# A change to a kernel

A Trainium2 kernel in Tile. Each change is traced through the code before it is run; then its result is given, and at the end why.

## The inputs

From the reference program:

~~~python
D_MODEL = 2048
BATCH = 1
SEQ = 256
DEPTH = 1
CTX_LEN = 256
GRID_W = 64
D_CONV = D_MODEL // 2
CONV_WIDTH = 31
CONV_PAD = (CONV_WIDTH - 1) // 2
D_HGRN = D_MODEL // 2
HGRN_HEAD_DIM = 128
HGRN_HEADS = D_HGRN // HGRN_HEAD_DIM
HGRN_CHUNK = 64
D_FF = 4 * D_MODEL
N_MOD = 6
EPS = 1e-6
D_IN = 5 * D_HGRN + 2 * D_CONV + 2 * D_MODEL
kernel_name = 'hybrid_conformer_hgrn2_diffusion_block'
_drawn_inputs = setup_inputs
def setup_inputs(seed: int = 0) -> dict:
    key = jax.random.key(seed)
    ks = jax.random.split(key, 24)
    f32 = jnp.float32
    def nrm(k, shape, scale):
        return jax.random.normal(k, shape, f32) * scale
    def gain(k, shape):
        return 1.0 + 0.05 * jax.random.normal(k, shape, f32)
    return {
        'x': nrm(ks[0], (BATCH, SEQ, D_MODEL), 1.0),
        'c': nrm(ks[1], (BATCH, D_MODEL), 1.0),
        'ctx': nrm(ks[2], (BATCH, CTX_LEN, D_MODEL), 1.0),
        'c_ctx': nrm(ks[3], (D_MODEL,), 1.0),
        'w_mod': nrm(ks[4], (DEPTH, D_MODEL, N_MOD * D_MODEL), 0.5 * D_MODEL ** -0.5),
        'b_mod': nrm(ks[5], (DEPTH, N_MOD * D_MODEL), 0.02),
        'norm_pre_mix': gain(ks[6], (DEPTH, D_MODEL)),
        'norm_post_mix': gain(ks[7], (DEPTH, D_MODEL)),
        'norm_pre_mlp': gain(ks[8], (DEPTH, D_MODEL)),
        'norm_post_mlp': gain(ks[9], (DEPTH, D_MODEL)),
        'w_in': nrm(ks[10], (DEPTH, D_MODEL, D_IN), D_MODEL ** -0.5),
        'conv_dw_w': nrm(ks[11], (DEPTH, CONV_WIDTH, D_CONV), CONV_WIDTH ** -0.5),
        'conv_dw_b': nrm(ks[12], (DEPTH, D_CONV), 0.02),
        'conv_ln_g': gain(ks[13], (DEPTH, D_CONV)),
        'conv_ln_b': nrm(ks[14], (DEPTH, D_CONV), 0.02),
        'conv_pw_w': nrm(ks[15], (DEPTH, D_CONV, D_MODEL), D_CONV ** -0.5),
        'hgrn_lb_logits': nrm(ks[16], (2, DEPTH + 1, D_HGRN), 0.5),
        'hgrn_norm_g': gain(ks[17], (DEPTH, D_HGRN)),
        'hgrn_out_w': nrm(ks[18], (DEPTH, D_HGRN, D_MODEL), D_HGRN ** -0.5),
        'w_out': nrm(ks[19], (DEPTH, D_MODEL, D_MODEL), D_MODEL ** -0.5),
        'mlp_w1': nrm(ks[20], (DEPTH, D_MODEL, D_FF), D_MODEL ** -0.5),
        'mlp_w2': nrm(ks[21], (DEPTH, D_FF, D_MODEL), D_FF ** -0.5),
    }
def setup_inputs(seed=0):
    import zlib
    import numpy as np
    out = dict(_drawn_inputs(seed))
    spreads = {}
    factors = {'ctx': 5.557,
     'c_ctx': 6.981,
     'norm_pre_mix': 3.022,
     'norm_post_mix': 3.584,
     'norm_pre_mlp': 3.554,
     'norm_post_mlp': 3.82,
     'conv_dw_b': 20.792,
     'conv_ln_g': 23.655,
     'conv_ln_b': 61.48,
     'hgrn_lb_logits': 6.371,
     'hgrn_norm_g': 5.442}
    for name, (base, spread) in spreads.items():
        noise = np.random.default_rng([zlib.crc32(name.encode()), seed]).standard_normal(out[name].shape)
        drawn = base * np.exp(spread * noise) if base else spread * noise
        out[name] = __import__('jax').numpy.asarray(drawn.astype(out[name].dtype))
    for name, factor in factors.items():
        out[name] = (out[name] * factor).astype(out[name].dtype)
    return out
~~~

## The kernel

This version passes the check below. Parts that the changes do not touch are left out, as marked.

~~~python
import collections
from contextlib import ExitStack
import numpy as np
import concourse.bass as bass
import concourse.tile as tile
from concourse import mybir
F32 = mybir.dt.float32
F32R = mybir.dt.float32r
I32 = mybir.dt.int32
U8 = mybir.dt.uint8
AF = mybir.ActivationFunctionType
ALU = mybir.AluOpType
P = 128
T = 256
# ... lines 15 to 46 left out
class Stream:
# ... lines 48 to 55 left out
    def add(self, ap, paged=False):
        self.items.append((ap, None, paged))
    def add_whole(self, ap, paged=False):
        self.items.append((ap, "whole", paged))
    def add_gemv(self, ap, fn):
        self.items.append((ap, fn, False))
    def fetch(self):
# ... lines 63 to 67 left out
            raw = kn.wp.tile([P, TW], F32, name="raw", tag="raw", bufs=RAWS)
        with ExitStack() as after:
            if kn.queued is not None and self.dma is not None:
                after.enter_context(kn.tc.issue_after(self.dma.ins))
            self.dma = kn.nc.sync.dma_start(raw, ap)
        self.raws.append(raw)
    def fetch_to(self, n):
        while len(self.raws) < n:
# ... lines 76 to 83 left out
    def prepare(self, behind=()):
# ... lines 85 to 87 left out
        raw = self.raws.popleft()
        kn = self.kn
        nc = kn.nc
        if fn is not None:
# ... lines 92 to 97 left out
            hi = kn.wp.tile([P, TW], F32R, name="whi", tag="whi", bufs=AHEAD)
            lo = kn.wp.tile([P, TW], F32R, name="wlo", tag="wlo", bufs=AHEAD)
        with ExitStack() as after:
# ... lines 101 to 103 left out
            kn.his.append(nc.scalar.activation(out=hi, in_=raw, func=AF.Copy))
            for ins in behind:
                after.enter_context(kn.tc.issue_after(ins.ins))
            kn.los.append(nc.vector.tensor_tensor(lo, raw, hi.bitcast(F32), op=ALU.subtract))
        self.ready.append((hi, lo))
    def next(self, ahead=AHEAD):
        while len(self.ready) < ahead and self.done < len(self.items):
            self.prepare()
        while ahead > 1 and self.done < len(self.items) and self.items[self.done][1] is not None:
            self.prepare()
        return self.ready.popleft()
class Kernel:
    def __init__(self, ctx, tc, a, out):
# ... lines 117 to 120 left out
        self.wp = ctx.enter_context(tc.tile_pool(name="wp", bufs=1))
        self.pg = ctx.enter_context(tc.tile_pool(name="pg", bufs=1))
        self.sp = ctx.enter_context(tc.tile_pool(name="sp", bufs=1))
        self.cp = ctx.enter_context(tc.tile_pool(name="cp", bufs=1))
        self.dr = ctx.enter_context(tc.tile_pool(name="dr", bufs=1, space=bass.MemoryType.DRAM))
        self.ps = ctx.enter_context(tc.tile_pool(name="ps", bufs=1, space=bass.MemoryType.PSUM))
# ... lines 127 to 131 left out
    def push(self, gen):
        self.bg.append(gen)
        return gen
    def pump(self, us):
        self.credit = max(self.credit, min(self.credit + us, 2.5))
        for gen in list(self.bg)[:LIVE]:
            while self.credit > 0:
# ... lines 139 to 141 left out
                except StopIteration:
                    self.bg.remove(gen)
                    break
                if cost is None:
                    break
                self.credit -= cost
    def finish(self, gen):
        while gen in self.bg:
# ... lines 150 to 152 left out
    def pe(self, fn, *args, **kw):
# ... lines 154 to 157 left out
        if self.queued is not None:
            self.queued.append(ins.ins)
# ... lines 160 to 162 left out
    def bank(self):
        return self.ps.tile([P, 512], F32, name="bank", tag="bank", bufs=8)
# ... lines 165 to 170 left out
    def at(self, pages, b, n=1):
# ... lines 172 to 182 left out
    def total(self, acc, out):
        t = self.small(T, "terms")
        self.nc.scalar.copy(out=t, in_=acc[:, T:])
# ... lines 186 to 197 left out
    def mm2(self, bank, w, x, ks, nk):
        nc = self.nc
        cut = lambda i: slice(i * P, (i + 1) * P)
        for i, k in enumerate(ks):
            nc.tensor.matmul(bank, w[0][:, cut(i)], x(k)[2], start=(k == 0), stop=False)
        for i, k in enumerate(ks):
            nc.tensor.matmul(bank[:, T:], w[1][:, cut(i)], x(k)[0], start=False, stop=(k == nk - 1))
# ... lines 205 to 209 left out
    def blocks(self, n, x, nk, evac, us, group=2, first=0):
        for b0 in range(first, first + n, group):
            accs = []
            for j in range(group):
                accs.append(self.bank())
# ... lines 215 to 221 left out
    def tokens(self, x, evac, us, end=False, nk=KT, groups=2, pairs=False, pre=None, halves=False, begin=None, turnwise=False, keep=False):
        order = [(tb, j) for j in range(2) for tb in range(2)] if pairs else [(tb, j) for tb in range(2) for j in range(2)]
        def banks(g):
            accs = [self.bank() for _ in range(4)]
            def part(w, k, tb, j):
                xh, xl = x(k)[:2]
                t, c = slice(tb * P, (tb + 1) * P), slice(j * 512, (j + 1) * 512)
                self.mm3r(accs[2 * tb + j], (xh[:, t], xl[:, t]), (w[0][:, c], w[1][:, c]), k == 0, k == (nk - END if end and g == groups - 1 and halves and (tb, j) == order[-1] else nk) - 1)
# ... lines 230 to 232 left out
        for g in range(groups if ahead else 0):
            self.room = not keep
            begun.append(banks(g))
            for k in range(ahead):
                if pre is not None:
# ... lines 238 to 242 left out
        for g in range(groups):
# ... lines 244 to 247 left out
            for k in range(ahead, n):
                self.room = not keep or not ahead and 4 <= k < 7
                if pre is not None:
# ... lines 251 to 256 left out
            if last and begin is not None:
# ... lines 258 to 274 left out
            for tb, j in order:
                if last and halves and (tb, j) == order[-1]:
                    accs[-1] = [accs[-1]]
                    for h in range(2):
                        accs[-1].append(self.bank()[:, :T])
# ... lines 280 to 284 left out
                    continue
# ... lines 286 to 309 left out
    def run(self):
# ... lines 311 to 318 left out
        nc.scalar.copy(out=self.ones_r, in_=self.ones)
# ... lines 320 to 369 left out
        for j in range(2):
            for b in range(32):
                gq.append((a["wmt"][j * 32 + b], lambda raw, j=j, b=b: self.dots(raw, j, b)))
        for i in range(2):
            for h in range(2):
                for k in range(KT):
                    gq.append((a["wm1"][(i * KT + k) * 2 + h], lambda raw, i=i, k=k, h=h: self.gemv(raw, i, k, h)))
# ... lines 377 to 435 left out
        for i in range(2):
            ps = self.bank()
            for n, k in enumerate(range(KP, KT)):
                self.pe(nc.tensor.transpose, out=ps[:, n * P:(n + 1) * P], in_=sc[:, i * KT + k:i * KT + k + 1].broadcast_to([P, P]), identity=v["ident"])
            nc.scalar.copy(out=srow[:, i * 512:(i + 1) * 512], in_=ps)
# ... lines 441 to 443 left out
        def turn_inputs():
            junk = [self.page(F32, "junk")[:, :TW] for i in range(2)]
            square = [None, None]
            for h in range(2):
                for i in range(2):
# ... lines 449 to 454 left out
                    for k in range(8 * h, 8 * h + 8, 2):
                        ps = self.bank()
# ... lines 457 to 465 left out
                        else:
                            with self.tc.issue_after(square[1].ins):
                                self.last = nc.scalar.copy(out=o, in_=pv)
# ... lines 469 to 471 left out
            ps = self.bank()
# ... lines 473 to 497 left out
        def forget():
            accs = [self.bank() for d in range(2)]
# ... lines 500 to 520 left out
        def modulate(k, ps, part):
            row = self.small(T, "row")
            with ExitStack() as after:
                for ins in self.last2[:1] if k else ():
                    after.enter_context(self.tc.issue_after(ins.ins))
                self.last = nc.scalar.copy(out=row, in_=ps)
            yield
            pt = self.bank()
# ... lines 529 to 531 left out
            with ExitStack() as after:
                if part is not None:
# ... lines 534 to 537 left out
            if part is not None:
                nc.vector.tensor_tensor(a_, a_, part[:, 0:2], op=ALU.add)
            self.scaled = nc.vector.tensor_scalar(out=Av[:, :, k], in0=a_, scalar1=bias1[:, k:k + 1], scalar2=v["g_pm"][:, k:k + 1], op0=ALU.add, op1=ALU.mult)
            if part is not None:
# ... lines 542 to 545 left out
            hp.append(self.page(F32R, f"h{k}"))
# ... lines 547 to 552 left out
            for i in range(2):
                hparts[i].append(hp[k][:, (1 - i) * 512:(2 - i) * 512])
            with ExitStack() as after:
                if self.last5 is not None:
# ... lines 557 to 575 left out
        def parts(q, *behind, lo=()):
            st.behind = [behind]
            st.prepare(lo)
            q.append(st.ready.popleft())
# ... lines 580 to 583 left out
        for k in range(KT):
            ps = self.bank()[:, :T]
            nk = KT if k < WHOLE else KP
            for t in range(nk // 4):
# ... lines 588 to 592 left out
                if k == 0 and t < nk // 4 - 1:
                    if t == 0:
                        idle = self.bank()
# ... lines 596 to 647 left out
        self.on = []
        self.osq = self.cp.tile([P, 2 * NH], F32, name="osq")
        self.ended = 0
        heads = []
        for h in range(NH):
            accs = []
            for d in range(2 * (h > 0)):
                accs.append(self.bank())
# ... lines 656 to 664 left out
            heads.append(self.push(self.head(h, e, self.vp[h // 4])))
# ... lines 666 to 699 left out
        for j in range(2):
            heads.append(self.push(self.readout(j)))
# ... lines 702 to 722 left out
        def turn_z():
            for k in range(0, KT, 2):
                ps = self.bank()
# ... lines 726 to 841 left out
        def up(q):
            def ev(tb, c, acc):
# ... lines 844 to 850 left out
                if (tb, c % 2) == (1, 1):
                    turns.setdefault(q, []).append(self.push(self.turn_hidden(hid, q, list(self.hidden))))
# ... lines 853 to 857 left out
        def down(q):
# ... lines 859 to 862 left out
            def ev(tb, c, acc):
                y = self.cut(y2, tb, c)
                if q == 0:
                    nc.scalar.copy(out=y, in_=acc)
# ... lines 867 to 889 left out
                for i in range(4):
                    x1, o = self.cut(xr, tb, i), self.out[tb * P:(tb + 1) * P, i * 512:(i + 1) * 512]
                    if end and i == 0:
                        halves = [(self.bank()[:, :T], slice(h * T, (h + 1) * T)) for h in range(2)]
                        for ps, s in halves:
# ... lines 895 to 898 left out
                        for ps, s in halves:
                            nc.tensor.matmul(ps, diag, self.cut(yp, tb, i)[:, s], start=False, stop=True)
                        for ps, s in halves:
                            nc.scalar.copy(out=x1[:, s], in_=ps)
                            nc.scalar.dma_start(o[:, s], x1[:, s])
                        continue
# ... lines 905 to 908 left out
            self.tokens(lambda k: (self.at(uh_, k), self.at(ul_, k)), ev, 1.4, end=q == 3, halves=q == 3, pre=pre, turnwise=True, keep=True)
# ... lines 910 to 912 left out
    def first_up(self, y, x, A, B, h2):
# ... lines 914 to 944 left out
        ps0 = self.bank()
# ... lines 946 to 948 left out
        accs = [[self.bank() for j in range(2)] for tb in range(2)]
# ... lines 950 to 967 left out
        ps1 = [self.bank()[:, :P] for j in range(2)]
# ... lines 969 to 977 left out
        ps2 = self.bank()
# ... lines 979 to 1007 left out
        for k in range(FIRST, KT):
            pair = 4 if k == FIRST else k + 2 if k % 2 == 0 else KT
            if pair < KT:
                ps = self.bank()
# ... lines 1012 to 1020 left out
            elif k < KT - 1:
# ... lines 1022 to 1045 left out
    def turn_hidden(self, hid, q, pages):
# ... lines 1047 to 1049 left out
        for tb in range(2):
            back.append(self.swapped(pages[tb]))
# ... lines 1052 to 1063 left out
    def warm(self, n=WARM):
        ps = self.bank()
# ... lines 1066 to 1096 left out
        nc.vector.scalar_tensor_tensor(raw, raw, 1.0, self.srow, op0=ALU.mult, op1=ALU.mult, accum_out=self.dot[:, 32 * j + b:32 * j + b + 1])
# ... lines 1098 to 1111 left out
            nc.scalar.activation(out=t, in_=s, func=AF.Sigmoid)
            nc.vector.tensor_tensor(s, s, t, op=ALU.mult)
        return row
    def gain_row(self, acc, i, h):
        nc = self.nc
        g, b = self.page(F32, "gain")[:, :TW], self.page(F32, "bias")[0:1, :TW]
        nc.gpsimd.dma_start(b, self.a["bgain"][2 * i + h:2 * i + h + 1, :])
        nc.gpsimd.dma_start(g, self.a["gain"][2 * i + h:2 * i + h + 1, :].partition_broadcast(P))
        yield None
        while not self.room:
            yield None
        nc.vector.tensor_tensor(acc[0:1, :], acc[0:1, :], b, op=ALU.add)
        parts = []
        for j in range(2):
            parts.append([self.sp.tile([P, 512], F32R, name="gpart", tag="t2", bufs=5) for i in range(2)])
            self.split(acc[:, j * 512:(j + 1) * 512], *parts[j])
            yield 1.2
        for _ in range(3 if i else 4):
            yield None
        row = self.grow[i, h] = self.page(F32, "gain_row")[:, :TW]
        banks = [self.bank() for _ in range(8 if i else 2)]
        for j in range(2):
            ps = banks[j]
            for n, w in enumerate(parts[j]):
                nc.tensor.matmul(ps, self.ones_r, w, start=(n == 0), stop=(n == 1))
            s = slice(j * 512, (j + 1) * 512)
            nc.vector.tensor_tensor(row[:, s], ps, g[:, s], op=ALU.mult)
            yield 0.6
    def values(self, ch, hx, tiles, begun=None):
        nc = self.nc
        accs = [self.bank() for _ in range(4)]
        for kq in range(begun is not None, 8):
            hi, lo = tiles()
            for k2 in range(2):
                k = 2 * kq + k2
                s = slice(k2 * 512, (k2 + 1) * 512)
                cuts = [(accs[2 * i + tb], slice(tb * P, (tb + 1) * P), *hx(i)(k)[:2]) for i in range(2) for tb in range(2)]
                first, last = k == 2 * (begun is not None), k == KT - 1
                def small_terms(o, t, xl):
                    self.pe(nc.tensor.matmul, o, xl[:, t], hi[:, s], start=False, stop=last)
                for o, t, xh, xl in cuts:
                    self.pe(nc.tensor.matmul, o, xh[:, t], hi[:, s], start=first, stop=False)
                    self.pe(nc.tensor.matmul, o, xh[:, t], lo[:, s], start=False, stop=False)
                    if k2:
                        small_terms(o, t, xl)
                if k2 == 0:
                    for o, t, xh, xl in cuts:
                        small_terms(o, t, xl)
                    yield
            if kq == 7:
                self.vp.append(begun or self.pages(2, F32, f"v{ch}"))
                for i in range(2):
                    for tb in range(2):
                        v, acc = self.vp[ch][i][:, tb * 512:(tb + 1) * 512], accs[2 * i + tb]
                        if begun:
                            nc.vector.tensor_tensor(v, acc, v, op=ALU.add)
                        else:
                            nc.scalar.copy(out=v, in_=acc)
            yield
    def values_begun(self, hx, w):
        nc = self.nc
        pages = self.pages(2, F32, "v1")
        for i in range(2):
            accs = [self.bank() for _ in range(2)]
            for k in range(2):
                s = slice(k * 512, (k + 1) * 512)
                xh, xl = hx(i)(k)[:2]
                for tb in range(2):
                    t, o = slice(tb * P, (tb + 1) * P), accs[tb]
                    self.pe(nc.tensor.matmul, o, xh[:, t], w[0][:, s], start=(k == 0), stop=False)
                    self.pe(nc.tensor.matmul, o, xh[:, t], w[1][:, s], start=False, stop=False)
                    self.pe(nc.tensor.matmul, o, xl[:, t], w[0][:, s], start=False, stop=(k == 1))
            for tb in range(2):
                self.last4 = nc.scalar.copy(out=pages[i][:, tb * 512:(tb + 1) * 512], in_=accs[tb])
        return pages
    def head(self, h, e, vp):
        nc = self.nc
        ev = e[:, :TW].rearrange("p (i t) -> p i t", t=T)
        for d in range(2):
            s = e[:, 2 * d * T:2 * (d + 1) * T]
# ... lines 1192 to 1197 stand in the diff
        q = self.at(self.qp, h)
        nc.vector.tensor_tensor(x6[:, 2 * T:4 * T].rearrange("p (i t) -> p i t", t=T), ev[:, 2:0:-1, :],
                                q.rearrange("p (o t) -> p o t", o=1).broadcast_to([P, 2, T]), op=ALU.mult)
        ks = self.small(T, "ksum")
        nc.vector.tensor_tensor(ks, x6[:, T:2 * T], x6[:, 4 * T:5 * T], op=ALU.add)
        yield 1.0
        sc = self.small(512, "sc")
        sc4 = sc.rearrange("p (c t) -> p c t", c=4)
        near = sc[:, P:2 * P]
        near2 = near.rearrange("p (b t) -> p b t", b=2)
        def halves(o, step, n, m):
            return bass.AP(x6.tensor, x6.offset + o, [x6.ap[0], [2 * m, n // (2 * m)], [step + m, 2], [1, m]])
        def side(name, o, step, m):
            t = self.small(T, name)
            nc.scalar.copy(out=t.rearrange("p (n s m) -> p n s m", s=2, m=m), in_=halves(o, step, T, m))
            return t
        def decay(m):
            lo = x6[:, 0:3 * T].rearrange("p (n w) -> p n w", w=2 * m)[:, :, 0:m]
            hi = x6[:, 3 * T:6 * T].rearrange("p (n w) -> p n w", w=2 * m)[:, :, m:2 * m]
            d = e[:, 0:4 * T].rearrange("p (n w) -> p n w", w=2 * m)
            nb = 3 * T // (2 * m)
            no = T // (2 * m)
            nc.vector.tensor_tensor(lo, lo, d[:, 0:nb, m:m + 1].broadcast_to([P, nb, m]), op=ALU.mult)
# ... lines 1221 to 1258 stand in the diff
                    nc.scalar.copy(out=near, in_=ps[:, n * P:(n + 1) * P])
# ... lines 1260 to 1274 stand in the diff
            nc.tensor.transpose(out=pt[:, j * P:(j + 1) * P], in_=x6[:, o:o + P], identity=self.v["ident"])
        kt = self.small(512, "kt")
        nc.scalar.copy(out=kt, in_=pt)
        yield None
        c = (h % 4) * P
        ps = self.bank()
        for d in range(2):
            for tb in range(2):
                nc.tensor.matmul(ps[:, d * P:(d + 1) * P], kt[:, (2 * d + tb) * P:(2 * d + tb + 1) * P],
                                 vp[1][:, tb * 512 + c:tb * 512 + c + P], start=(tb == 0), stop=(tb == 1))
        st = self.small(T, "state")
        nc.scalar.copy(out=st, in_=ps[:, 0:T])
        yield None
        po = self.bank()
        for tb in range(2):
            o = po[:, tb * P:(tb + 1) * P]
            for d in range(2):
                nc.tensor.matmul(o, x6[:, (3 - d) * T + tb * P:(3 - d) * T + (tb + 1) * P], st[:, d * P:(d + 1) * P], start=(d == 0), stop=False)
            for sb in range(2):
                nc.tensor.matmul(o, sc[:, sb * T + tb * P:sb * T + (tb + 1) * P], vp[0][:, sb * 512 + c:sb * 512 + c + P], start=False, stop=(sb == 1))
        if h % PB == 0:
            self.on.append(self.page(F32, "o"))
        o = self.at(self.on, h)
        nc.scalar.copy(out=o, in_=po[:, :T])
        for tb in range(2):
            junk = self.small(P, "junk")
            nc.scalar.activation(out=junk, in_=o[:, tb * P:(tb + 1) * P], func=AF.Square, accum_out=self.osq[:, 2 * h + tb:2 * h + tb + 1])
        self.ended += 1
    def readout(self, j):
        nc = self.nc
        while self.ended < 4 * (j + 1):
            yield None
        r = self.osq[:, 8 * j:8 * j + 8]
        self.rstd(r, r, 1.0 / P)
        for h in range(4 * j, 4 * j + 4):
            o = self.at(self.on, h)
            for tb in range(2):
                s = o[:, tb * P:(tb + 1) * P]
                nc.vector.scalar_tensor_tensor(s, s, self.osq[:, 2 * h + tb:2 * h + tb + 1], self.sg[tb][:, h * P:(h + 1) * P], op0=ALU.mult, op1=ALU.mult)
            yield 0.5
            yield None
            ps = self.bank()
            for tb in range(2):
                nc.tensor.transpose(out=ps[:, tb * P:(tb + 1) * P], in_=o[:, tb * P:(tb + 1) * P], identity=self.v["ident"])
            g = self.v["hng"][:, h:h + 1]
            hi, lo = self.rp[h][:, :T], self.rp[h][:, T:]
            nc.scalar.activation(out=hi, in_=ps[:, :T], func=AF.Copy, scale=g)
            nc.vector.scalar_tensor_tensor(lo, ps[:, :T], g, hi.bitcast(F32), op0=ALU.mult, op1=ALU.subtract)
            yield 0.5
    def conv(self, uhv, uvv):
        nc, v = self.nc, self.v
        y = self.pages(2, F32, "conv")
        dww = v["dww"].rearrange("p (b w) -> p b w", b=8)
        out = lambda b: self.at(y, b).rearrange("p (r w) -> p r w", r=ROWS)
        n = 0
        for w in (PAD, *(w for w in range(CW) if w != PAD)):
            for b in range(4):
                src, c = uhv[b][:, :, w:w + GW], dww[:, b, w:w + 1]
                if w == PAD:
                    nc.vector.tensor_scalar(out=out(b), in0=src, scalar1=c, scalar2=v["dwb"][:, b:b + 1], op0=ALU.mult, op1=ALU.add)
                else:
                    nc.vector.scalar_tensor_tensor(out(b), src, c, out(b), op0=ALU.mult, op1=ALU.add)
                n += 1
                if n % 4 == 0:
                    yield 1.6
        for b in range(4, 8):
            o, u = out(b), uvv[:, b - 4, :].rearrange("p (r w) -> p r w", r=ROWS)
            nc.vector.tensor_scalar(out=o, in0=u, scalar1=dww[:, b, PAD:PAD + 1], scalar2=v["dwb"][:, b:b + 1], op0=ALU.mult, op1=ALU.add)
            for dr in (-3, -2, -1, 1, 2, 3):
                r0, r1 = max(0, -dr), min(ROWS, ROWS - dr)
                nc.vector.scalar_tensor_tensor(o[:, r0:r1], u[:, r0 + dr:r1 + dr], dww[:, b, PAD + dr:PAD + dr + 1], o[:, r0:r1], op0=ALU.mult, op1=ALU.add)
            yield 1.6
        bc = lambda r: r.rearrange("p (o t) -> p o t", o=1).broadcast_to([P, PB, T])
        kt_ = lambda pg: pg[:, :TW].rearrange("p (b t) -> p b t", b=PB)
        def sums(src):
            red = self.small(512, "lnred")
            for j in range(2):
                nc.vector.tensor_reduce(red[:, j * T:(j + 1) * T], kt_(src[j]).rearrange("p b t -> p t b"), axis=mybir.AxisListType.X, op=ALU.add)
            return red
        def mean(red):
            m = self.bank()
# ... lines 1356 to 1365 left out
        nc.scalar.copy(out=mu, in_=m[:, :T])
# ... lines 1367 to 1396 left out
def _masks():
    s, t = np.arange(P)[:, None] % 64, np.arange(64)[None, :]
    out = []
    for m in LEVELS:
        out.append((s // (2 * m) == t // (2 * m)) & (s // m != t // m))
# ... lines 1402 to 1462 left out
~~~

## The check

Each version is built for the chip and then run in the instruction-level simulator with its race detector on. The run must end, and the outputs must be finite and agree with the reference within bounds. A version can fail by a data race, a semaphore race, a deadlock, NaN or inf, wrong values, a read of memory that it has not written, or a refusal by the build. The simulator fills memory that was never written with NaN and refuses most reads of bytes that still belong to an earlier tile. Tile gives a tile its slot at its first write; tiles of one tag take their slots in the order in which the code first writes them, while other ready work may be reordered; a deadlock over slots is found when the kernel is built.

## Change 1, to the kernel above

~~~diff
--- before.py
+++ after.py
@@ -1192,6 +1192,8 @@
             nc.vector.tensor_scalar(out=s, in0=s, scalar1=self.lbm[:, 8 * d + h:8 * d + h + 1], scalar2=self.lb[:, 8 * d + h:8 * d + h + 1],
                                     op0=ALU.mult, op1=ALU.add)
         yield 0.7
+        while self.ended < h - 1:
+            yield None
         x6 = self.sp.tile([P, 6 * T], F32, name="x6", tag="x6", bufs=2)
         nc.scalar.activation(out=x6[:, 0:2 * T], in_=e[:, 0:2 * T], func=AF.Copy, scale=-1.0, bias=1.0)
         nc.scalar.activation(out=x6[:, 4 * T:6 * T], in_=e[:, 2 * T:4 * T], func=AF.Copy, scale=-1.0, bias=1.0)
@@ -1221,38 +1223,32 @@
             nc.vector.tensor_tensor(hi, hi, d[:, no:no + nb, 0:1].broadcast_to([P, nb, m]), op=ALU.mult)
             if m < 128:
                 nc.vector.tensor_tensor(d[:, :, 0:1], d[:, :, 0:1], d[:, :, m:m + 1], op=ALU.mult)
-        for levels in ((0, 1, 2), (4, 8, 16), (32, 64, 128)):
+        for levels in ((0, 1, 2, 4), (8, 16, 32, 64)):
             ops = []
             for m in levels:
                 if m == 0:
                     ops.append((m, ks, q))
-                    continue
-                if m == 128:
+                elif m == 64:
+                    ops.append((m, None, None))
+                else:
+                    left = side("left", T, 3 * T, m)
+                    right = side("right", 2 * T, T, m) if m != levels[-1] else None
+                    ops.append((m, left, right))
                     yield None
-                    break
-                left = side("left", T, 3 * T, m)
-                right = None
-                if m != levels[-1]:
-                    right = side("right", 2 * T, T, m)
-                ops.append((m, left, right))
-                yield None
-                if right is not None:
-                    decay(m)
-                    yield 1.2
+                    if right is not None:
+                        decay(m)
+                        yield 1.2
+            yield None
             ps = self.bank()
             for n, (m, left, right) in enumerate(ops):
                 for b in range(2):
                     for g in range(2):
                         o = b * P + g * 64
-                        r = b * P + (1 - g) * 64 if m == 64 else o
-                        nc.tensor.matmul(ps[64 * g:64 * g + 64, n * P + b * 64:n * P + b * 64 + 64], left[:, o:o + 64],
-                                         right[:, r:r + 64] if right is not None else halves(2 * T + o, T, 64, m), start=True, stop=True)
-            if levels[-1] == 128:
-                far = self.bank()
-                for b in range(2):
-                    w = x6[:, T:T + P] if b == 0 else x6[:, 4 * T + P:5 * T]
-                    r = x6[:, 3 * T + P:4 * T] if b == 0 else x6[:, 2 * T:2 * T + P]
-                    nc.tensor.matmul(far[:, b * P:(b + 1) * P], w, r, start=True, stop=True)
+                        if m == 64:
+                            w, r = x6[:, T + o + 3 * T * g:][:, :64], x6[:, 2 * T + b * P + (1 - g) * (T + 64):][:, :64]
+                        else:
+                            w, r = left[:, o:o + 64], right[:, o:o + 64] if right is not None else halves(2 * T + o, T, 64, m)
+                        nc.tensor.matmul(ps[64 * g:64 * g + 64, n * P + b * 64:n * P + b * 64 + 64], w, r, start=True, stop=True)
             for n, (m, _, _) in enumerate(ops):
                 pv = ps[:, n * P:(n + 1) * P].rearrange("p (b t) -> p b t", b=2)
                 if m == 0:
@@ -1260,15 +1256,21 @@
                 elif m == 64:
                     for g in range(2):
                         nc.scalar.copy(out=sc4[64 * g:64 * g + 64, 0::3, 64 - 64 * g:128 - 64 * g], in_=pv[64 * g:64 * g + 64])
+                        nc.scalar.copy(out=sc4[64 * g:64 * g + 64, 0::3, 64 * g:64 * g + 64], in_=near2[64 * g:64 * g + 64])
                 else:
                     i = LEVELS.index(m)
                     nc.vector.copy_predicated(near2, self.masks[:, i:i + 1, :].broadcast_to([P, 2, 64]), pv)
-            if levels[-1] == 128:
-                for g in range(2):
-                    nc.scalar.copy(out=sc4[64 * g:64 * g + 64, 0::3, 64 * g:64 * g + 64], in_=near2[64 * g:64 * g + 64])
-                nc.scalar.copy(out=sc4[:, 1:3, :], in_=far[:, :T].rearrange("p (b t) -> p b t", b=2))
             decay(levels[-1])
-            yield 1.8
+            yield 1.9
+        yield None
+        far = self.bank()
+        for b in range(2):
+            w = x6[:, T:T + P] if b == 0 else x6[:, 4 * T + P:5 * T]
+            r = x6[:, 3 * T + P:4 * T] if b == 0 else x6[:, 2 * T:2 * T + P]
+            nc.tensor.matmul(far[:, b * P:(b + 1) * P], w, r, start=True, stop=True)
+        nc.scalar.copy(out=sc4[:, 1:3, :], in_=far[:, :T].rearrange("p (b t) -> p b t", b=2))
+        decay(128)
+        yield 1.2
         yield None
         pt = self.bank()
         for j, o in enumerate((0, P, 5 * T, 5 * T + P)):
~~~

### Trace

1. Hunks in order.
- A gate `while self.ended < h - 1: yield None` goes before the `x6` tile (tag "x6", bufs=2).
- Level groups change from (0,1,2), (4,8,16), (32,64,128) to (0,1,2,4), (8,16,32,64). This touches the `left`/`right` tiles of `small(T, ..)` and one bank per group.
- Level 64 reads `x6` directly instead of the side copies.
- The copies of `near2` into `sc4` move into the m == 64 branch.
- `far`, its evacuation and `decay(128)` move after the loop, with new yields.

2. Meaning of `x6` (T=256). Columns 0:2T are 1-e0, 1-e1. Columns 2T:4T are q*e2, q*e1, through `ev[:, 2:0:-1, :]`. Columns 4T:6T are 1-e2, 1-e3. Forward keys are block 1 and forward queries block 3; backward keys are block 4 and backward queries block 2.

3. Is every decay still applied once, in order? Old: 1, 2 | 4, 8, 16 | 32, 64, 128.
- New group 1: m=1 and m=2 have `right`, so decay(1) and decay(2) run in the first loop. m=4 equals `levels[-1]`, so its decay follows evacuation.
- New group 2: 8, 16 and 32 decay in the first loop, and decay(64) runs after evacuation.
- decay(128) follows `far`. The sequence is 1,2,4,8,16,32,64,128, each once.

4. Is each operand taken before its own decay? `side("left", ..., 4)` comes after decay(2) and before decay(4). The moving operand `halves(2 * T + o, T, 64, 4)` is read by the matmuls before `decay(levels[-1])` in code, so Tile adds the write-after-read wait on `x6`. Its pattern is [8, 8], [260, 2], [1, 4], or 64 columns. For o=192 it starts at 704 and ends at 704+56+260+3=1023, inside 1536. The old code used this form with m=2 and m=16.

5. Level 64, all four (b, g):
- b=0,g=0: w starts at 256 (block 1 lower); r starts at 512+320=832, which is 3T+64 (block 3 upper).
- b=0,g=1: w starts at 256+64+768=1088, or 4T+64 (block 4 upper); r starts at 512 (block 2 lower).
- b=1,g=0: w at 384, r at 640+320=960=3T+192.
- b=1,g=1: w at 256+192+768=1216; r at 640.
The old side tile gave block 1 lower / block 4 upper on the left and block 2 lower / block 3 upper on the right, with r flipped to the other half. These are the same values, after decay(32) and before decay(64). The largest end is 1280, inside 1536. Both operands are fp32 SBUF, 128 partitions by 64 columns, the widths used before.

6. Does the conditional parse correctly? `w, r = left[...], right[...] if right is not None else halves(...)` binds the condition to the second element only, as intended. In group 2, `left=None` exists only for m=64, which takes the other branch.

7. PSUM width. Four ops times P=128 columns is 512 fp32, exactly 2 KiB. The last op is n=3: columns 384 to 511. Every matmul has start=True, stop=True and its own region. The Trainium skill's PSUM page says that `first_mm` clears bits, not data, so finished regions keep their values. The bank is written, evacuated and dropped with no yield between, and `far` likewise. Formerly `ps` and `far` were open together; now one bank is open at a time.

8. Is `near2` complete when copied out? m=0 fills `near` in group 1, then 1, 2, 4 are predicated in. Group 2 evacuates n=0,1,2 (8, 16, 32) before n=3 (64), so the copies to `sc4[..., 0::3, 64*g:64*g+64]` follow seven levels. Their source is sc4 block 1 and their destination blocks 0 and 3, disjoint. The m=64 values fill the other 64-column half of blocks 0 and 3. `near2` is overwritten only later, by `sc4[:, 1:3, :]` from `far`. All of `sc` is written before the output matmuls. The table `LEVELS` is printed by use only; indices 1 to 32 are the ones the old code also looked up.

9. `far`: w from block 1 lower 128 with r from block 3 upper 128, and block 4 upper with block 2 lower. It runs after decay(64) and before decay(128), as before. Its columns go to c=1 (sb=0, tb=1) and c=2 (sb=1, tb=0), matching `sc[:, sb * T + tb * P...]`. The transposes for `pt` come after decay(128), as before.

10. Can the gate spin for ever? h=0 compares with -1 and h=1 with 0, so both pass. h=2 needs one ended head, h=7 needs six. Heads are pushed in order and `pump` visits the oldest first, so the awaited head is ahead in `self.bg`. `readout` already waits on `self.ended` by the same yield, including under `finish`, whose body is left out. The gate lets at most two heads hold `x6`, equal to its two slots, so a third head cannot write small tiles while waiting for `x6`.

11. Small-tile slots. Outstanding until the group's matmuls, old: group 1 held ks, l1, r1, l2 = 4; group 2 held l4, r4, l8, r8, l16 = 5; group 3 held 4. New: group 1 holds ks, l1, r1, l2, r2, l4 = 6; group 2 holds l8, r8, l16, r16, l32, r32 = 6. Two interleaved heads may hold 12 against 10. Would that exceed the slots of that tag? The body of `small` is left out, so the count is not known. The gate bounds the demand at two heads, but this stays the open risk, with a cycle found at build as the outcome. `sc` and `kt` demand per head is unchanged.

12. Delayed heads keep their `e` pages longer. The page slot counts are left out too, so no cycle can be shown.

13. Weighing. Values, bounds, bank width and ordering all close. The riskiest new access is level 64 reading `x6` directly, closed by `decay(levels[-1])` standing after the matmuls. The remaining danger is a slot deadlock on the small tag, which no printed line demonstrates. The forecast is a pass, with deadlock as the alternative.

Verdict before the run: it passes the check (chance of passing: 73 in 100).

### Result

The version passed the check.

## Why change 1 passed

A near version deadlocked:

~~~text
DeadlockException: Deadlock detected!
Tile x6_3375 (needed by I-3376, InstActivation from kernel.py::1196) is waiting for a slot of tag 'x6' (without tag= or offset=, a tile's tag is its name) of pool 'sp' (bufs=2); all of that tag's slots are held by x6_2895, x6_3188.
Tile whi_3621 (needed by I-3623, InstActivation from kernel.py::104) is waiting for a slot of tag 'whi' (without tag= or offset=, a tile's tag is its name) of pool 'wp' (bufs=4); all of that tag's slots are held by whi_3333, whi_3389, whi_3480, whi_3531.
[cut]
~~~

From that version to this one:

~~~diff
--- before.py
+++ after.py
@@ -1193,4 +1193,6 @@
                                     op0=ALU.mult, op1=ALU.add)
         yield 0.7
+        while self.ended < h - 1:
+            yield None
         x6 = self.sp.tile([P, 6 * T], F32, name="x6", tag="x6", bufs=2)
         nc.scalar.activation(out=x6[:, 0:2 * T], in_=e[:, 0:2 * T], func=AF.Copy, scale=-1.0, bias=1.0)
~~~

The easiest place to break is the tag `x6`, which has `bufs=2` and whose tile each head holds from its first activation to the matmuls that fill `po`. The printed gate `while self.ended < h - 1: yield None` stands before `self.sp.tile([P, 6 * T], ...)`. `self.ended += 1` comes after every use of `x6` in a head. Head h therefore passes only when at most one earlier head is unfinished, and at most two `x6` tiles are wanted at once.

The near version lacks only those two gate lines. Its message has `x6_3375` waiting for a slot while `x6_2895` and `x6_3188` hold both. `whi_3621`, a weight tile, waits as well, with all four `whi` slots held. A later head had its `x6` written into the code before an earlier one's last reads. Its first activation and the `whi` activation are both ScalarE work. The likely cycle is that weight preparation cannot go on, so the matmuls that would release the older heads cannot either; the cut message does not show every link.

The deciding rule comes from the check's text and the message: a tile takes its slot at its first write, in code order within its tag, and a cycle over slots is found at build.

On a chip. No chip run of this version is shown, and a pass in the simulator leaves that open.

The trace in hindsight. The forecast was right. Step 10 decided it: "at most two heads hold `x6`, equal to its two slots" is exactly what the gate provides, and the near version's message confirms that a third claimant deadlocks. Step 11's counts recompute to 4, 5 and 4 before and 6 and 6 after, so 12 against 10 for two heads. Step 13 placed the remaining danger on the small tag, while the near version's message names `x6` and `whi`. The pass settles the open doubts of steps 10, 11 and 12 for this version: the gate ends under `finish`, and neither the small tiles nor the held `e` pages deadlock. Those steps rested on the left-out bodies of `finish` and `small` and on page slot counts.

To carry over. When interleaved generators each hold a tile of a tag with few slots, check that a gate before the tile's first write limits the live generators to the slot count, and that the counter it reads rises only after the tile's last use and can still rise while the gate yields.
